# A change to a kernel

A Trainium2 kernel in Tile. Each change is traced through the code before it is run; then its result is given, and at the end why.

## The inputs

From the reference program:

~~~python
D_MODEL = 1024
BATCH = 1
SEQ = 256
DEPTH = 2
N_MIXERS = 2
N_A = (DEPTH + 1) // 2
N_B = DEPTH // 2
SSM_EXPAND = 2
D_INNER = SSM_EXPAND * D_MODEL
SSM_HEAD_DIM = 64
SSM_HEADS = D_INNER // SSM_HEAD_DIM
SSM_GROUPS = 8
SSM_HPG = SSM_HEADS // SSM_GROUPS
SSM_STATE = 128
CONV_K = 4
CONV_DIM = D_INNER + 2 * SSM_GROUPS * SSM_STATE
SSM_IN_DIM = D_INNER + CONV_DIM + SSM_HEADS
NORM_GROUP = D_INNER // SSM_GROUPS
CHUNK = 128
DT_MIN = 0.001
DT_MAX = 0.1
MLA_HEADS = 16
Q_LORA = 384
KV_LORA = 256
QK_NOPE = 64
QK_ROPE = 32
V_DIM = 64
QK_DIM = QK_NOPE + QK_ROPE
MLA_IN_DIM = Q_LORA + KV_LORA + QK_ROPE
ROPE_THETA = 10000.0
Q_BLOCK = 128
D_FF = 2816
EPS = 1e-6
kernel_name = "hybrid_ssd_mla_macaron_trunk"
~~~

The reference program's inputs, by name, type and shape:

~~~text
x: float32 [1, 256, 1024]
positions: int32 [1, 256]
norm_w: float32 [2, 3, 1024]
ffn_w_gate: float32 [2, 2, 1024, 2816]
ffn_w_up: float32 [2, 2, 1024, 2816]
ffn_w_down: float32 [2, 2, 2816, 1024]
ssm_w_in: float32 [1, 1024, 6176]
ssm_conv_w: float32 [1, 4, 4096]
ssm_conv_b: float32 [1, 4096]
ssm_dt_bias: float32 [1, 32]
ssm_a_log: float32 [1, 32]
ssm_d: float32 [1, 32]
ssm_norm_w: float32 [1, 2048]
ssm_w_out: float32 [1, 2048, 1024]
mla_w_in: float32 [1, 1024, 672]
mla_q_a_norm: float32 [1, 384]
mla_kv_a_norm: float32 [1, 256]
mla_w_q_b: float32 [1, 384, 1536]
mla_w_kv_b: float32 [1, 256, 2048]
mla_q_norm: float32 [1, 96]
mla_k_norm: float32 [1, 96]
mla_w_out: float32 [1, 1024, 1024]
~~~

## The kernel

This version passes the check below. Parts that the changes do not touch are left out, as marked.

~~~python
import math
from contextlib import ExitStack
import numpy as np
import concourse.bass as bass
import concourse.tile as tile
from concourse import mybir
from concourse._compat import with_exitstack
F32 = mybir.dt.float32
F32R = mybir.dt.float32r
BF16 = mybir.dt.bfloat16
I32 = mybir.dt.int32
AF = mybir.ActivationFunctionType
ALU = mybir.AluOpType
AX = mybir.AxisListType
PSUM = bass.MemoryType.PSUM
P = 128
T = 256
NB = T // P
D = 1024
KD = D // P
FF = 2816
KF = FF // P
DI = 2048
HD = 64
NH = 32
NG = 8
KC = 4
EPS = 1e-6
QL, KVL, NOPE, ROPE, VD, MH = 384, 256, 64, 32, 64, 16
QK = NOPE + ROPE
UNIT = 8
NARROW = 32
THETA = 10000.0
AHEAD, SPLIT = 4, 5
S_NW, S_CW, S_CB, S_DS, S_SN, S_QA, S_KA = 0, 48, 176, 208, 224, 240, 243
S_DTB, S_AL, S_QN, S_KN, S_QC, S_KC, S_END = 245, 309, 373, 469, 565, 566, 567
C_ID, C_U, C_TM, C_NEG, C_IF, C_END = 0, 128, 256, 384, 512, 528
def unit_sizes():
    def cut(n):
        return [UNIT] * (n // UNIT) + ([n % UNIT] if n % UNIT else [])
    ffn = cut(KF * KD * 2) + cut(KD * KF)
    narrow = [KD * NARROW // P]
    ssm = narrow + [UNIT] * 64
    mla = cut(KD * 5) + narrow + ([8] + [6, 3] * 2 + [8]) * 2 + cut(64)
    before = ffn + ssm + ffn + ffn
    return before + mla + ffn, len(ffn), len(before)
SIZES, SSM0, MLA0 = unit_sizes()
HALVED = KD // 2
POOL_UNITS = [MLA0 + n for n in range(18, 26)]
EARLY = (MLA0 + 6, MLA0 + 11, MLA0 + 12, MLA0 + 17)
EARLY_BC = tuple(SSM0 + n for n in range(1, 5))
class Stream:
    def __init__(self, nc, wpool, src):
        self.nc, self.pool, self.src = nc, wpool, src
        self.sizes = SIZES
        self.offs = [0]
        for n in self.sizes:
            self.offs.append(self.offs[-1] + n * P * P)
        self.raw, self.parts = {}, {}
        self.loaded = self.split = 0
        self.unit, self.pos = 0, 0
        self.tc, self.behind = None, None
        self.limit = len(SIZES)
    def load(self, upto):
        while self.loaded < min(upto, len(self.sizes)):
# ... lines 66 to 70 left out
            t = self.pool.tile([P, UNIT * P], F32, tag="raw", name="raw", bufs=AHEAD)
            src = self.src[self.offs[u] : self.offs[u + 1]].rearrange("(p c) -> p c", p=P)
            for c in self.pieces(u):
                if u < HALVED:
                    next(self.beside)
                self.nc.sync.dma_start(t[:, c], src[:, c])
            self.raw[u] = t
            self.loaded += 1
    def pieces(self, u, count=1):
        n = self.sizes[u] * P
        w = n // (2 if u < HALVED else count)
        return [slice(c, c + w) for c in range(0, n, w)]
    def cut(self, upto):
        while self.split < min(upto, len(self.sizes)):
# ... lines 85 to 89 left out
            self.load(u + 1)
            raw = self.raw.pop(u)
            self.split += 1
            if self.sizes[u] == KD * NARROW // P:
                t = self.pool.tile([P, UNIT * P], F32R, tag="whi", name="whi", bufs=SPLIT)
# ... lines 95 to 102 left out
            hi = self.pool.tile([P, UNIT * P], F32R, tag="whi", name="whi", bufs=SPLIT)
            lo = self.pool.tile([P, UNIT * P], F32R, tag="wlo", name="wlo", bufs=SPLIT)
# ... lines 105 to 107 left out
            for c in self.pieces(u, 4 if u in POOL_UNITS else 1):
                ins = eng.tensor_tensor(
                    out=lo[:, c], in0=raw[:, c], in1=hi[:, c].bitcast(F32), op=ALU.subtract
                )
                if u in POOL_UNITS and self.behind is not None:
                    self.tc.add_manual_dep(
                        ins.ins, self.behind.ins.name,
                        mybir.DependencyInfo(
                            mybir.DependencyClass.Sync, mybir.DependencyReason.DATA
                        ),
                        reason="the port that DVE and Pool share",
                    )
            self.parts[u] = (hi, lo)
    def early(self, pool, u, tags=None):
        n = self.sizes[u] * P
        raw = self.pool.tile([P, UNIT * P], F32, tag="raw", name="raw", bufs=AHEAD)
# ... lines 124 to 126 left out
        if tags is None:
            hi = pool.tile([P, n], F32R, tag=f"hi{u}", name=f"hi{u}", bufs=1)
            lo = pool.tile([P, n], F32R, tag=f"lo{u}", name=f"lo{u}", bufs=1)
        else:
            hi, lo = (
                pool.tile([P, n], F32R, tag=t, name=f"{w}{u}", bufs=b)
                for w, (t, b) in zip(("hi", "lo"), tags)
            )
        self.nc.scalar.copy(hi, raw[:, :n])
        eng = self.nc.gpsimd if tags is None else self.nc.vector
        eng.tensor_tensor(
            out=lo, in0=raw[:, :n], in1=hi.bitcast(F32), op=ALU.subtract
        )
        self.parts[u] = (hi, lo)
    def ahead(self):
        self.load(self.unit + SPLIT)
        self.cut(min(self.unit + SPLIT - 1, self.limit))
    def narrow(self):
        assert self.pos == 0
        self.ahead()
        self.unit += 1
        return self.parts.pop(self.unit - 1)
    def next(self, n=1):
        if self.pos == 0:
            self.ahead()
        hi, lo = self.parts[self.unit]
        s = slice(self.pos * P, (self.pos + n) * P)
        self.pos += n
        assert self.pos <= self.sizes[self.unit]
        if self.pos == self.sizes[self.unit]:
            self.parts.pop(self.unit)
            self.unit, self.pos = self.unit + 1, 0
        return hi[:, s], lo[:, s]
@with_exitstack
def trunk(ctx: ExitStack, tc: tile.TileContext, xt, pos, wts, small, consts, out):
    nc = tc.nc
    cp = ctx.enter_context(tc.tile_pool(name="cp", bufs=1))
    wp = ctx.enter_context(tc.tile_pool(name="wp", bufs=4))
    sp = ctx.enter_context(tc.tile_pool(name="sp", bufs=2))
    dp = ctx.enter_context(tc.tile_pool(name="dp", bufs=1, space=bass.MemoryType.DRAM))
    psa = ctx.enter_context(tc.tile_pool(name="psa", bufs=4, space=PSUM))
    psm = ctx.enter_context(tc.tile_pool(name="psm", bufs=4, space=PSUM))
    sm = cp.tile([P, S_END], F32, name="sm")
    cst = cp.tile([P, C_END], F32, name="cst")
    x = cp.tile([P, KD, T], F32, name="x")
    xp = cp.tile([P, KD, 2, T], F32R, name="xp")
    xh, xl = xp[:, :, 0], xp[:, :, 1]
    ones = cp.tile([P, 1], F32, name="ones")
    nc.gpsimd.memset(ones, 1.0)
    used = cp.tile([P, 1], F32, name="used")
    nc.scalar.copy(used, ones)
    nw = cp.tile([P, KD], F32, name="nw")
    nc.gpsimd.dma_start(nw, small[:, S_NW : S_NW + KD])
    def load_x():
        for d in range(KD):
            yield nc.sync.dma_start(x[:, d], xt[:, d])
    ws = Stream(nc, wp, wts)
    ws.tc = tc
    ws.beside = load_x()
    ws.load(HALVED)
    ident = cst[:, C_ID : C_ID + P]
    mhalf = cp.tile([P, 32], F32, name="mhalf")
    nc.gpsimd.memset(mhalf, -0.5)
    def acc_ps():
        return psa.tile([P, 2 * T], F32, tag="acc", name="acc")
    def misc_ps():
        return psm.tile([P, 2 * T], F32, tag="misc", name="misc")
    def mm3(o, w, h, l, start, stop):
        nc.tensor.matmul(o, w[0], h, start=start, stop=False)
        nc.tensor.matmul(o, w[0], l, start=False, stop=False)
        nc.tensor.matmul(o, w[1], h, start=False, stop=stop)
    def mm2(o, w, hl, start, stop):
        ops = [
            (o, w[0], hl.rearrange("p a t -> p (a t)")),
            (o[:, :T], w[1], hl[:, 0]),
        ]
        for i, (dst, a, b) in enumerate(ops if start else ops[::-1]):
            nc.tensor.matmul(dst, a, b, start=start and i == 0, stop=stop and i == 1)
    def mm_narrow(o, w, k):
        both = w[:, k].rearrange("p a c -> p (a c)")
        nc.tensor.matmul(o[: 2 * NARROW], both, xh[:, k], start=k == 0, stop=False)
        nc.tensor.matmul(o[: 2 * NARROW], both, xl[:, k], start=False, stop=k == KD - 1)
    def mm3t(o, h, l, w, start, stop):
        nc.tensor.matmul(o, h, w[0], start=start, stop=False)
        nc.tensor.matmul(o, l, w[0], start=False, stop=False)
        nc.tensor.matmul(o, h, w[1], start=False, stop=stop)
    def two_part(hi, lo, src):
        nc.scalar.copy(hi, src)
        nc.vector.tensor_tensor(out=lo, in0=src, in1=hi.bitcast(F32), op=ALU.subtract)
    def scaled_parts(hi, lo, src, w):
        nc.scalar.activation(hi, src, AF.Copy, scale=w)
        nc.vector.scalar_tensor_tensor(
            out=lo, in0=src, scalar=w, in1=hi.bitcast(F32), op0=ALU.mult, op1=ALU.subtract
        )
    def add_square(acc, src, first):
        if first:
            nc.gpsimd.tensor_tensor(out=acc, in0=src, in1=src, op=ALU.mult)
            return
        sq = sp.tile([P, T], F32, tag="sq", name="sq")
        nc.gpsimd.tensor_tensor(out=sq, in0=src, in1=src, op=ALU.mult)
        nc.gpsimd.tensor_tensor(out=acc, in0=acc, in1=sq, op=ALU.add)
    def rs_col(acc, n, ps=None, by_act=False):
        ps = misc_ps() if ps is None else ps
        for b in range(NB):
            nc.tensor.matmul(
                ps[:, b : b + 1], acc[:, b * P : (b + 1) * P], ones, start=True, stop=True
            )
        v = sp.tile([P, NB], F32, tag="rsv", name="rsv")
        if by_act:
            nc.scalar.activation(v, ps[:, :NB], AF.Copy, scale=1.0 / n, bias=EPS)
        else:
            nc.vector.tensor_scalar(
                out=v, in0=ps[:, :NB], scalar1=1.0 / n, scalar2=EPS, op0=ALU.mult, op1=ALU.add
            )
        r = sp.tile([P, NB], F32, tag="rsc", name="rsc", bufs=4)
        nc.gpsimd.tensor_tensor(out=r, in0=v, in1=mhalf[:, :NB], op=ALU.pow)
        return r
    def spread(r, ps=None):
        ps = misc_ps() if ps is None else ps
        for b in range(NB):
            nc.tensor.transpose(
                ps[:, b * P : (b + 1) * P], r[:, b : b + 1].broadcast_to([P, P]), ident
            )
        return ps
    tabled = []
    def in_turn(ins):
        if tabled:
            tc.add_manual_dep(
                ins.ins, tabled[-1].ins.name,
                mybir.DependencyInfo(
                    mybir.DependencyClass.NoSync, mybir.DependencyReason.DATA
                ),
                reason="order of tables",
            )
        tabled.append(ins)
    accs = {}
    def use_x(n, d):
        if n is None:
            nc.sync.dma_start(out[:, d], x[:, d])
            return
        w = sm[:, S_NW + n * KD + d : S_NW + n * KD + d + 1] if n else nw[:, d : d + 1]
        scaled_parts(xh[:, d], xl[:, d], x[:, d], w)
        if n == 0:
            return
        if d == 0:
            accs[n] = sp.tile([P, T], F32, tag="xsq", name="xsq")
        add_square(accs[n], x[:, d], d == 0)
    def make_rs(n, half=False):
        ps = spread(rs_col(accs.pop(n), D))
        rs = sp.tile([P, T], F32, tag="rs", name="rs")
        nc.vector.tensor_copy(rs, ps[:, :T])
        if not half:
            return rs, None
        rh = sp.tile([P, T], F32, tag="rh", name="rh", bufs=1)
        nc.scalar.mul(rh, ps[:, :T], 0.5)
        return rs, rh
    def pair(ap, n=2):
        return ap.unsqueeze(1).broadcast_to([P, n, T])
    def wide(ap):
        return ap.rearrange("p (a t) -> p a t", t=T)
    def ffn(n, nxt, early=()):
        early = list(early)
        with tc.tile_pool(name="fp", bufs=2) as fp:
            ap = fp.tile([P, KF, 2, T], F32R, name="ap", bufs=1)
            def both(ps, tag):
                t = fp.tile([P, T], F32, tag=tag, name=tag)
                nc.scalar.copy(t, ps[:, T:])
                nc.vector.tensor_tensor(out=t, in0=ps[:, :T], in1=t, op=ALU.add)
                return t
            def gated(q, pg, pu):
                g = both(pg, "g")
                u = both(pu, "u")
                nc.vector.tensor_tensor(out=g, in0=g, in1=rs, op=ALU.mult)
                s = fp.tile([P, T], F32, tag="s", name="s")
                in_turn(nc.scalar.activation(s, g, AF.Silu))
                nc.vector.tensor_tensor(out=u, in0=u, in1=s, op=ALU.mult)
                two_part(ap[:, q, 0], ap[:, q, 1], u)
            ps = [misc_ps(), acc_ps(), misc_ps(), acc_ps()]
            for k in range(KD):
                for o in ps:
                    mm2(o, ws.next(), xp[:, k], k == 0, k == KD - 1)
            if n == 0:
                nc.sync.dma_start(cst, consts)
                nc.sync.dma_start(sm, small)
                sq = fp.tile([P, KD, T], F32, name="x2", bufs=1)
                for h in (slice(0, 4), slice(4, 8)):
                    nc.scalar.activation(sq[:, h], x[:, h], AF.Square)
                for h in (4, 2, 1):
                    nc.vector.tensor_tensor(
                        out=sq[:, :h], in0=sq[:, :h], in1=sq[:, h : 2 * h], op=ALU.add
                    )
                accs[n] = sq[:, 0]
            rs, rh = make_rs(n, True)
            for j in range(2):
                gated(j, ps[2 * j], ps[2 * j + 1])
            for q in range(2, KF):
                pg, pu = misc_ps(), acc_ps()
                for k in range(KD):
                    mm2(pg, ws.next(), xp[:, k], k == 0, k == KD - 1)
                    mm2(pu, ws.next(), xp[:, k], k == 0, k == KD - 1)
                gated(q, pg, pu)
                if early and q % 4 == 0:
                    ws.early(*early.pop(0))
            assert not early
            for d in range(KD):
                ps = acc_ps()
                y = fp.tile([P, T], F32, tag="y", name="y")
                if d < KD - 1:
                    for k in range(KF):
                        mm2(ps, ws.next(), ap[:, k], k == 0, k == KF - 1)
                    nc.scalar.copy(y, ps[:, T:])
                    nc.vector.tensor_tensor(out=y, in0=ps[:, :T], in1=y, op=ALU.add)
                    nc.vector.tensor_tensor(out=y, in0=y, in1=rh, op=ALU.mult)
                else:
                    for k in range(KF):
                        mm3(ps[:, :T], ws.next(), ap[:, k, 0], ap[:, k, 1], k == 0, k == KF - 1)
                    nc.vector.tensor_tensor(out=y, in0=ps[:, :T], in1=rh, op=ALU.mult)
                nc.vector.tensor_tensor(out=x[:, d], in0=x[:, d], in1=y, op=ALU.add)
                use_x(nxt, d)
    def ssm(n, nxt, sep):
        with tc.tile_pool(name="mp", bufs=2) as mp:
            U = cst[:, C_U : C_U + P]
            ups = [mp.tile([P, 2, KC - 1 + T], F32, name=f"up{i}", bufs=1) for i in range(2)]
            for u in ups:
                nc.gpsimd.memset(u[:, :, : KC - 1], 0.0)
            count = [0]
            def proj(o):
                for k in range(KD):
                    mm3(o, ws.next(), xh[:, k], xl[:, k], k == 0, k == KD - 1)
            def conv(ps, tiles, dst):
                up = ups[count[0] % 2]
                count[0] += 1
                nc.vector.tensor_tensor(
                    out=up[:, :, KC - 1 :], in0=wide(ps), in1=pair(rs), op=ALU.mult
                )
                a = mp.tile([P, 2, T], F32, tag="ca", name="ca")
                b = mp.tile([P, 2, T], F32, tag="cb", name="cb")
                def w(t, k):
                    return sm[:, S_CW + t * KC + k : S_CW + t * KC + k + 1]
                for j, t in enumerate(tiles):
                    nc.scalar.activation(
                        a[:, j], up[:, j, 0:T], AF.Identity,
                        bias=sm[:, S_CB + t : S_CB + t + 1], scale=w(t, 0),
                    )
                    nc.scalar.activation(b[:, j], up[:, j, 1 : 1 + T], AF.Copy, scale=w(t, 1))
                for j in range(2):
                    nc.gpsimd.tensor_tensor(out=a[:, j], in0=a[:, j], in1=b[:, j], op=ALU.add)
                for k in (2, 3):
                    for j, t in enumerate(tiles):
                        nc.vector.scalar_tensor_tensor(
                            out=a[:, j], in0=up[:, j, k : k + T], scalar=w(t, k), in1=a[:, j],
                            op0=ALU.mult, op1=ALU.add,
                        )
                in_turn(nc.scalar.activation(dst, a, AF.Silu))
            st, outs = {}, []
            def proj_ps():
                return misc_ps() if outs else acc_ps()
            def stage_bc(g, pb=None):
                if pb is None:
                    pb = proj_ps()
                    proj(pb[:, :T])
                proj(pb[:, T:])
                bc = mp.tile([P, 2, T], F32, tag="bc", name="bc", bufs=4)
                conv(pb, (16 + g, 24 + g), bc)
                st[g, "bc"] = bc
            pd, pb = acc_ps(), acc_ps()
            wd = ws.narrow()
            for k in range(KD):
                mm_narrow(pd[:, :T], wd, k)
                mm3(pb[:, :T], ws.next(), xh[:, k], xl[:, k], k == 0, k == KD - 1)
            rs, _ = make_rs(n)
            dtr = mp.tile([2 * NH, T], F32, tag="row", name="dtr", bufs=1)
            nc.vector.tensor_tensor(
                out=dtr, in0=pd[: 2 * NH, :T], in1=rs[: 2 * NH], op=ALU.mult
            )
            stage_bc(0, pb)
            def small_tile(name, w=2 * NH):
                return mp.tile([P, w], F32, name=name, bufs=1)
            ps = misc_ps()
            for b in range(NB):
                nc.tensor.transpose(
                    ps[:, b * 2 * NH : (b + 1) * 2 * NH], dtr[:, b * P : (b + 1) * P],
                    ident[: 2 * NH, : 2 * NH],
# ... lines 410 to 448 left out
            def sums():
                ps = misc_ps()
                ones_p = ones.broadcast_to([P, P])
                nc.tensor.matmul(ps[:, : 2 * NH], U, dta, start=True, stop=False)
                nc.tensor.matmul(ps[:, NH : 2 * NH], ones_p, dta[:, :NH], start=False, stop=True)
                bias = small_tile("bias")
                nc.vector.tensor_scalar_mul(bias, ps[:, : 2 * NH], -1.0)
                ps = misc_ps()
                nc.tensor.matmul(ps[:NH, :P], dta[:, :NH], U, start=True, stop=True)
                nc.tensor.matmul(ps[:NH, P:T], dta[:, NH:], U, start=True, stop=False)
                nc.tensor.matmul(ps[:NH, P:T], dta[:, :NH], ones_p, start=False, stop=True)
                ac = mp.tile([NH, T], F32, tag="row", name="ac", bufs=1)
                nc.scalar.copy(ac, ps[:NH, :T])
                acd = dp.tile([NH, T], F32, name="acd")
                nc.sync.dma_start(acd, ac)
                return bias, acd
            def stage_a(g):
                bc = st.pop((g, "bc"))
                ps = misc_ps()
                nc.tensor.matmul(ps[:, :T], bc[:, 0, :P], bc[:, 1], start=True, stop=True)
                nc.tensor.matmul(
                    ps[:, T : T + P], bc[:, 0, P:], bc[:, 1, P:], start=True, stop=True
                )
                cb = mp.tile([P, 3 * P], F32, tag="cbm", name="cbm")
                nc.scalar.copy(cb, ps[:, : 3 * P])
                acb = sep.tile([P, 4, T], F32, tag="acb", name="acb", bufs=2)
                nc.sync.dma_start(
                    acb, acd[4 * g : 4 * g + 4].unsqueeze(0).broadcast_to([P, 4, T])
                )
                mask = cst[:, C_TM : C_TM + P].unsqueeze(1).broadcast_to([P, 4, P])
                acm = mp.tile([P, 4, P], F32, tag="acm", name="acm")
                nc.vector.tensor_tensor(
                    out=acb[:, :, :P], in0=acb[:, :, :P], in1=mask, op=ALU.add
                )
                nc.vector.tensor_tensor(out=acm, in0=acb[:, :, P:], in1=mask, op=ALU.add)
                ms = []
                for hp in range(2):
                    dec = sep.tile([P, 2, 3 * P], F32, tag="dec", name="dec", bufs=6)
                    for j in range(2):
                        h = 4 * g + 2 * hp + j
                        in_turn(nc.scalar.activation(
                            dec[:, j, :T], acb[:, 2 * hp + j], AF.Exp, bias=bias[:, h : h + 1]
                        ))
                        in_turn(nc.scalar.activation(
                            dec[:, j, T:], acm[:, 2 * hp + j], AF.Exp,
                            bias=bias[:, NH + h : NH + h + 1],
                        ))
                    nc.vector.tensor_tensor(
                        out=dec, in0=dec,
                        in1=cb.unsqueeze(1).broadcast_to([P, 2, 3 * P]),
                        op=ALU.mult,
                    )
                    ms.append(dec)
                st[g, "m"] = ms
            def stage_t(g):
                xs = st[g, "x"]
                ps = misc_ps()
                for b in range(NB):
                    for j in range(2):
                        nc.tensor.transpose(
                            ps[:, (2 * b + j) * P : (2 * b + j + 1) * P],
                            xs[:, j, b * P : (b + 1) * P], ident,
                        )
                xd = mp.tile([P, NB, 4, HD], F32, tag="xd", name="xd")
                nc.vector.tensor_tensor(
                    out=xd, in0=ps.rearrange("p (b h c) -> p b h c", b=NB, h=4),
                    in1=dt.rearrange("p (b h) -> p b h", b=NB)[:, :, 4 * g : 4 * g + 4]
                    .unsqueeze(3).broadcast_to([P, NB, 4, HD]),
                    op=ALU.mult,
                )
                st[g, "xd"] = xd
            def stage_y(g):
                xs, zs, xd, ms = (st.pop((g, k)) for k in ("x", "z", "xd", "m"))
                ps = misc_ps()
                for hp in range(2):
                    for j in range(2):
                        o = ps[j * HD : (j + 1) * HD, hp * T : (hp + 1) * T]
                        nc.tensor.matmul(
                            o, xd[:, 0, 2 * hp + j], ms[hp][:, j, :T], start=True, stop=False
                        )
                        nc.tensor.matmul(
                            o[:, P:], xd[:, 1, 2 * hp + j], ms[hp][:, j, T:],
                            start=False, stop=True,
                        )
                y = mp.tile([P, 2, T], F32, tag="tmp", name="y", bufs=3)
                for j in range(2):
                    t = 2 * g + j
                    nc.vector.scalar_tensor_tensor(
                        out=y[:, j], in0=xs[:, j], scalar=sm[:, S_DS + t : S_DS + t + 1],
                        in1=ps[:, j * T : (j + 1) * T], op0=ALU.mult, op1=ALU.add,
                    )
                gt = mp.tile([P, 2, T], F32, tag="gt", name="gt")
                sq = mp.tile([P, 2, T], F32, tag="tmp", name="sq2", bufs=3)
                for j in range(2):
                    nc.gpsimd.tensor_tensor(
                        out=gt[:, j], in0=y[:, j], in1=zs[:, j], op=ALU.mult
                    )
                nc.scalar.activation(sq, gt, AF.Square)
                nc.gpsimd.tensor_tensor(out=sq[:, 0], in0=sq[:, 0], in1=sq[:, 1], op=ALU.add)
                st[g, "g"], st[g, "q"] = gt, sq[:, 0]
            def stage_n(g, ps=None):
                st[g, "r"] = rs_col(st.pop((g, "q")), 2 * P, ps, True)
            def stage_o(g, ps=None):
                gt = st.pop((g, "g"))
                ps = spread(st.pop((g, "r")), ps)
                gn = mp.tile([P, 2, T], F32, tag="tmp", name="gn", bufs=3)
                for j in range(2):
                    t = 2 * g + j
                    nc.vector.scalar_tensor_tensor(
                        out=gn[:, j], in0=gt[:, j], scalar=sm[:, S_SN + t : S_SN + t + 1],
                        in1=ps[:, :T], op0=ALU.mult, op1=ALU.mult,
                    )
                yh = mp.tile([P, 2, T], F32R, tag="yh", name="yh", bufs=3)
                yl = mp.tile([P, 2, T], F32R, tag="yl", name="yl", bufs=3)
                two_part(yh, yl, gn)
                st[g, "y"] = yh, yl
            def stage_out(g, d0=0, d1=KD):
                yh, yl = st[g, "y"]
                if not outs:
                    outs.extend(acc_ps() for _ in range(KD // 2))
                for d in range(d0, d1):
                    o = outs[d // 2][:, d % 2 * T : (d % 2 + 1) * T]
                    for k in range(2):
                        mm3(
                            o, ws.next(), yh[:, k], yl[:, k],
                            g == 0 and d % 2 == 0 and k == 0,
                            g == NG - 1 and d % 2 == 1 and k == 1,
                        )
                    if g == NG - 1 and d % 2 == 1:
                        both = x[:, d - 1 : d + 1]
                        nc.vector.tensor_tensor(
                            out=both, in0=both, in1=wide(outs[d // 2]), op=ALU.add
                        )
                        use_x(nxt, d - 1)
                        use_x(nxt, d)
            def stage_x(g):
                px = proj_ps()
                proj(px[:, :T])
                proj(px[:, T:])
                xs = mp.tile([P, 2, T], F32, tag="xs", name="xs", bufs=3)
                conv(px, (2 * g, 2 * g + 1), xs)
                st[g, "x"] = xs
            def stage_z(g):
                pz = proj_ps()
                proj(pz[:, :T])
                proj(pz[:, T:])
                zt = mp.tile([P, 2, T], F32, tag="tmp", name="zt", bufs=3)
                nc.vector.tensor_tensor(out=zt, in0=wide(pz), in1=pair(rs), op=ALU.mult)
                zs = mp.tile([P, 2, T], F32, tag="zs", name="zs", bufs=3)
                in_turn(nc.scalar.activation(zs, zt, AF.Silu))
                st[g, "z"] = zs
            def stage_on(g):
                ps = misc_ps()
                if g > 2:
                    stage_o(g - 3, ps)
                stage_n(g - 2, ps[:, T:])
            stage_bc(1)
            last = NG - 1
            for g in range(NG):
                stage_x(g)
                if g == 0:
                    bias, acd = sums()
                if g > 1:
                    stage_on(g)
                stage_z(g)
                if g:
                    stage_y(g - 1)
                stage_a(g)
                if g + 2 < NG:
                    stage_bc(g + 2)
                if g == last:
                    break
                stage_t(g)
                if g > 2:
                    stage_out(g - 3)
            with tc.manual_schedule(engines={mybir.EngineType.PE}):
                stage_out(last - 3, 0, 3)
                stage_t(last)
                stage_out(last - 3, 3, 5)
                stage_on(last + 1)
                stage_out(last - 3, 5, 8)
                stage_y(last)
                stage_out(last - 2, 0, 4)
                stage_o(last - 1)
                stage_out(last - 2, 4, 8)
                stage_n(last)
                stage_out(last - 1, 0, 3)
                stage_o(last)
                stage_out(last - 1, 3, 8)
                stage_out(last)
    def angles():
        pi_ = cp.tile([P, NB], I32, name="pi_")
        nc.gpsimd.dma_start(pi_, pos)
        pt = cp.tile([P, NB], F32, name="pt")
        nc.vector.tensor_copy(pt, pi_)
        ang = cp.tile([P, NB, 16], F32, name="ang")
        for b in range(NB):
            nc.vector.tensor_scalar_mul(ang[:, b], cst[:, C_IF : C_IF + 16], pt[:, b : b + 1])
        tn = cp.tile([P, NB, 16], F32, name="tn")
        big = 1.5 * 2.0**23
        nc.vector.tensor_scalar(
            out=tn, in0=ang, scalar1=1.0 / (2 * math.pi), scalar2=big,
            op0=ALU.mult, op1=ALU.add,
        )
        nc.vector.tensor_scalar_add(tn, tn, -big)
        c1 = 6.28125
        c2 = float(np.float32(np.round((2 * math.pi - c1) * 2**21) / 2**21))
        c3 = 2 * math.pi - c1 - c2
        for c in (c1, c2, c3):
            nc.vector.scalar_tensor_tensor(
                out=ang, in0=tn, scalar=-c, in1=ang, op0=ALU.mult, op1=ALU.add
            )
        lim = float(np.nextafter(np.float32(math.pi), np.float32(0)))
        nc.vector.tensor_scalar(
            out=ang, in0=ang, scalar1=lim, scalar2=-lim, op0=ALU.min, op1=ALU.max
        )
        sn = cp.tile([P, NB, 16], F32, name="sn")
        cs = cp.tile([P, NB, 16], F32, name="cs")
        nc.scalar.activation(sn, ang, AF.Sin)
        nc.scalar.activation(cs, ang, AF.Sin, scale=0.5)
        nc.vector.scalar_tensor_tensor(
            out=cs, in0=cs, scalar=-2.0, in1=cs, op0=ALU.mult, op1=ALU.mult
        )
        nc.vector.tensor_scalar_add(cs, cs, 1.0)
        def gained(name, w):
            out = []
            for j, (tab, o) in enumerate(((cs, 0), (sn, 16), (cs, 16), (sn, 0))):
                t = cp.tile([P, NB, 16], F32, name=f"{name}{j}")
                nc.gpsimd.tensor_tensor(
                    out=t, in0=tab, in1=w[:, o : o + 16].unsqueeze(1).broadcast_to([P, NB, 16]),
                    op=ALU.mult,
                )
                out.append(t)
            return out
# ... lines 683 to 686 left out
    def mla(n, nxt, ep):
        with tc.tile_pool(name="lp", bufs=2) as lp:
            def one(name, shape, dt=F32):
                return lp.tile(shape, dt, name=name, bufs=1)
# ... lines 691 to 708 left out
            def latent(i, ps):
                lat = lp.tile([P, T], F32, tag="lat", name="lat", bufs=3)
                nc.vector.tensor_tensor(out=lat, in0=ps, in1=rs, op=ALU.mult)
                c = S_QA + i if i < 3 else S_KA + i - 3
                scaled_parts(lh[:, i], ll[:, i], lat, sm[:, c : c + 1])
                key = "q" if i < 3 else "kv"
                if i in (0, 3):
                    accs[key] = sp.tile([P, T], F32, tag="xsq", name="xsq")
                add_square(accs[key], lat, i in (0, 3))
            def proj():
                ps = acc_ps()
                for k in range(KD):
                    mm3(ps[:, :T], ws.next(), xh[:, k], xl[:, k], k == 0, k == KD - 1)
                return ps
            p3, p4 = acc_ps(), acc_ps()
            for k in range(KD):
                a = (xh[:, k], xl[:, k], k == 0, k == KD - 1)
                mm3(p3[:, :T], ws.next(), *a)
                mm3(p4[:, :T], ws.next(), *a)
            rs, _ = make_rs(n)
            latent(3, p3[:, :T])
            latent(4, p4[:, :T])
            latent(0, proj()[:, :T])
            latent(1, proj()[:, :T])
            rkv = rs_col(accs.pop("kv"), KVL)
            latent(2, proj()[:, :T])
            pr_ = acc_ps()
            wr = ws.narrow()
            for k in range(KD):
                mm_narrow(pr_[:, :T], wr, k)
# ... lines 739 to 763 left out
            def rope(dst, src, nh, tabs):
                a, b = src[:, :, :, :16], src[:, :, :, 16:]
                ts = []
                for j, (part, tab) in enumerate(zip((a, b, b, a), tabs)):
                    t = lp.tile([P, NB, 8, 16], F32, tag=f"ro{j}", name="ro", bufs=1)[:, :, :nh]
# ... lines 769 to 779 left out
            def keys(i, ss):
                w = [ws.next(4), ws.next(4)]
                for b in range(NB):
                    ps = acc_ps()
# ... lines 784 to 789 left out
                    sq = lp.tile([P, 8, NOPE], F32, tag="ksq", name="ksq")
                    nc.scalar.activation(sq, wide_ps, AF.Square, scale=rkv[:, b : b + 1])
                    nc.vector.tensor_reduce(out=ss[:, b, :8], in_=sq, axis=AX.X, op=ALU.add)
            def queries(c, ss, o0, nq):
                w = [ws.next(3) for _ in range(3)]
                for b in range(NB):
                    ps = acc_ps()
# ... lines 797 to 804 left out
                    sq = lp.tile([P, 4, QK], F32, tag="qsq", name="qsq")
                    nc.scalar.activation(sq, wide_ps, AF.Square, scale=rq[:, b : b + 1])
                    for o, (c0, c1) in enumerate(((0, NOPE), (NOPE, QK))):
                        s0 = o0 + o * nq
                        nc.vector.tensor_reduce(
                            out=ss[:, b, s0 : s0 + 4], in_=sq[:, :, c0:c1], axis=AX.X,
                            op=ALU.add,
                        )
            def normed(name, ss, hk, hq):
# ... lines 814 to 820 left out
                def scaled(s0, a):
                    return nc.vector.tensor_tensor(
                        out=a, in0=a,
                        in1=r[:, :, s0 : s0 + a.shape[2]].unsqueeze(3)
                        .broadcast_to(list(a.shape)),
                        op=ALU.mult,
                    )
# ... lines 828 to 832 left out
                yield first
                ws.behind = scaled(nk, qc[:, :, q0:q1, :NOPE])
                yield ws.behind
            def values_of(i):
                w = [ws.next(4), ws.next(4)]
                for b in range(NB):
                    ps = acc_ps()
                    t = slice(b * P, (b + 1) * P)
                    for k in range(2):
                        mm3t(ps, lh[:, 3 + k, t], ll[:, 3 + k, t], w[k], k == 0, k == 1)
                    nc.scalar.activation(
                        vt[:, b, i * 512 : (i + 1) * 512], ps, AF.Copy, scale=rkv[:, b : b + 1]
                    )
            def to_heads(dst, src, h0, w=None):
                ps = misc_ps()
                for h in range(2):
                    for b in range(NB):
                        o = (2 * h + b) * P
                        nc.tensor.transpose(ps[:QK, o : o + P], src[:, b, h0 + h], ident)
                wide_ps = ps[:QK].rearrange("p (h t) -> p h t", h=2)
                if w is None:
                    nc.scalar.copy(dst, wide_ps)
                else:
                    nc.scalar.activation(dst, wide_ps, AF.Copy, scale=w)
            rq = rs_col(accs.pop("q"), QL)
            ps = misc_ps()
            for b in range(NB):
                nc.tensor.transpose(
                    ps[:, b * 2 * ROPE : (b + 1) * 2 * ROPE], kr0[:, b * P : (b + 1) * P],
                    ident[: 2 * ROPE, : 2 * ROPE],
# ... lines 863 to 886 left out
            values_of(0)
            ws.limit = MLA0 + 18
            steps = normed("c", ss[2], (8, 16), (8, 16))
            def second(h):
# ... lines 891 to 895 left out
                if 0 < h < 5:
                    step = next(steps)
                    if h > 1:
                        tc.add_manual_dep(
                            step.ins, done[h - 2].ins.name,
                            mybir.DependencyInfo(
                                mybir.DependencyClass.NoSync, mybir.DependencyReason.DATA
                            ),
                            reason="order of VectorE",
                        )
                if h == 5:
                    ws.limit = len(SIZES)
                    ws.cut(MLA0 + 21)
            def scores(h, qT, kT):
                ps = misc_ps()
                i = h % 2
                nc.tensor.matmul(ps[:, :T], qT[:, i, P:], kT[:, i], start=True, stop=False)
                nc.tensor.matmul(
                    ps[:, T : T + P], qT[:, i, :P], kT[:, i, :P], start=False, stop=False
                )
                nc.tensor.matmul(ps[:, P : T + P], idb, neg.rearrange("p a c -> p (a c)"), start=False, stop=True)
                mx = lp.tile([P, NB], F32, tag="mx", name="mx", bufs=4)
                sums = lp.tile([P, NB], F32, tag="sums", name="sums", bufs=4)
                pr = lp.tile([P, 3 * P], F32, tag="pr", name="pr", bufs=4)
                for b, sl in ((0, slice(T, 3 * P)), (1, slice(0, T))):
                    nc.vector.tensor_reduce(
                        out=mx[:, b : b + 1], in_=ps[:, sl], axis=AX.X, op=ALU.max, negate=True
                    )
                    nc.scalar.activation(
# ... lines 925 to 928 left out
                for b, sl in ((0, slice(T, 3 * P)), (1, slice(0, T))):
                    last = nc.vector.tensor_scalar_mul(pr[:, sl], pr[:, sl], sums[:, b : b + 1])
                return pr, last
            def turned(pr):
                ps = misc_ps()
                for i, o in enumerate((1, 2, 0)):
                    nc.tensor.transpose(
                        ps[:, o * P : (o + 1) * P], pr[:, i * P : (i + 1) * P], ident
                    )
                pT = lp.tile([P, 3 * P], F32, tag="pT", name="pT", bufs=4)
                nc.vector.tensor_copy(pT, ps[:, : 3 * P])
                return pT
            heads = []
            def values(i, pT):
                ps = acc_ps()
                for c, b, q in ((slice(0, T), 0, slice(0, T)), (slice(P, T), 1, slice(T, 3 * P))):
                    for j in range(2):
                        h = 2 * i + j
                        nc.tensor.matmul(
                            ps[j * VD : (j + 1) * VD, c], vt[:, b, h * VD : (h + 1) * VD],
                            pT[j][:, q], start=b == 0, stop=b == 1,
                        )
                if i % 4 == 0:
                    u = (EARLY[0], EARLY[2])[i // 4]
                    heads.append([
                        ep.tile([P, 4, T], F32R, tag=f"{n}{u}", name=f"o{n}", bufs=1)
# ... lines 955 to 958 left out
            def out_half(i, d):
                ps = acc_ps()
                for k in range(4):
                    oh, ol = heads[i]
                    mm3(ps[:, :T], ws.next(), oh[:, k], ol[:, k], k == 0, k == 3)
                nc.vector.tensor_tensor(out=x[:, d], in0=x[:, d], in1=ps[:, :T], op=ALU.add)
                if i == 1:
                    use_x(nxt, d)
            qTs, prs, pTs, done = {}, {}, {}, {}
            def turn_heads(h):
                kT = lp.tile([QK, 2, T], F32, tag="kT", name="kT", bufs=2)
                to_heads(kT, kc, h, wc)
                qT = lp.tile([QK, 2, T], F32, tag="qT", name="qT", bufs=2)
                to_heads(qT, qc, h)
                qTs[h // 2] = qT, kT
            turn_heads(0)
            for h in range(MH + 4):
# ... lines 976 to 979 left out
                if 0 <= h - 2 < MH:
                    pTs[h - 2] = turned(prs.pop(h - 2))
                if 0 <= h - 4 < MH and h % 2:
                    values((h - 5) // 2, [pTs.pop(h - 5), pTs.pop(h - 4)])
                second(h)
                if 0 <= h - 12 < KD:
# ... lines 986 to 988 left out
    ps = misc_ps()
    for i in range(10):
        nc.tensor.matmul(
            ps[:, :P], ones.broadcast_to([P, P]), ones.broadcast_to([P, P]), start=True, stop=True
        )
    for d in range(KD):
# ... lines 995 to 999 left out
    for i, (f, n) in enumerate(plan):
        nxt = n + 1 if i + 1 < len(plan) else None
        if i == 0:
            sep = early.enter_context(tc.tile_pool(name="sep", bufs=1))
# ... lines 1004 to 1009 left out
        elif i == 3:
            ep = early.enter_context(tc.tile_pool(name="ep", bufs=1))
# ... lines 1012 to 1019 left out
def tiles_of(w):
    k, m = w.shape
    return w.reshape(k // P, P, m // P, P).transpose(0, 2, 1, 3)
def packed_weights(a):
    seq = []
    def add(ts):
        seq.append(np.ascontiguousarray(ts.reshape(-1, P, P)))
    def ffn(i, j):
        g, u = tiles_of(a["ffn_w_gate"][i, j]), tiles_of(a["ffn_w_up"][i, j])
        gu = np.stack([g, u])
        add(gu[:, :, :2].transpose(1, 2, 0, 3, 4))
        add(gu[:, :, 2:].transpose(2, 1, 0, 3, 4))
        add(tiles_of(a["ffn_w_down"][i, j]).transpose(1, 0, 2, 3))
    def by_column(w):
        add(tiles_of(w).transpose(1, 0, 2, 3))
    def by_pair(w0, w1):
        add(np.stack([tiles_of(w0)[:, 0], tiles_of(w1)[:, 0]], 1))
    def narrow(w):
        w = w.reshape(KD, P, NARROW).transpose(1, 0, 2).reshape(P, KD * NARROW)
        add(w.reshape(P, -1, P).transpose(1, 0, 2))
# ... lines 1040 to 1043 left out
    def bc(g):
        by_column(wb[:, P * g : P * g + P])
        by_column(wc[:, P * g : P * g + P])
    def out(g):
        by_column(a["ssm_w_out"][0][256 * g : 256 * g + 256])
# ... lines 1049 to 1078 left out
    tiles = np.concatenate(seq)
# ... lines 1080 to 1088 left out
def packed_small(a):
    def cols(v):
        return v.reshape(-1, P).T
    def rows(v):
        return np.broadcast_to(v.reshape(1, -1), (P, v.size))
    def headed(v):
        return np.concatenate([v, v[: P - v.size]]).reshape(P, 1)
    conv = a["ssm_conv_w"][0].reshape(KC, 32, P).transpose(2, 1, 0).reshape(P, 32 * KC)
    parts = [
# ... lines 1098 to 1100 left out
        rows(np.tile(a["ssm_dt_bias"][0], 2)), rows(np.tile(a["ssm_a_log"][0], 2)),
# ... lines 1102 to 1107 left out
def constants():
    i = np.arange(P)
    upper = (i[:, None] <= i[None, :]).astype(np.float32)
    out = np.zeros((P, C_END), np.float32)
    out[:, C_ID : C_ID + P] = np.eye(P)
    out[:, C_U : C_U + P] = upper
    out[:, C_TM : C_TM + P] = np.where(i[:, None] > i[None, :], -1e30, 0.0)
    out[:, C_NEG : C_NEG + P] = np.where(i[None, :] > i[:, None], -1e30, 0.0)
    inv = 1.0 / (THETA ** (np.arange(0, ROPE, 2, dtype=np.float32) / np.float32(ROPE)))
    out[:, C_IF : C_IF + 16] = inv.astype(np.float32)[None]
    return out
def kernel(**inputs):
# ... lines 1120 to 1129 left out
    }
    nc = bacc.Bacc("TRN2", target_bir_lowering=False, num_devices=1)
    args = [
        nc.dram_tensor(n, v.shape, mybir.dt.from_np(v.dtype), kind="ExternalInput").ap()
        for n, v in arrays.items()
    ]
    args.append(nc.dram_tensor("out", (P, KD, T), F32, kind="ExternalOutput").ap())
    with tile.TileContext(nc, schedule_with_timeline_sim=True) as tc:
        trunk(tc, *args)
    r = run_bass_kernel_spmd(nc, [arrays], core_ids=[0])
# ... lines 1140 to 1142 left out
~~~

## The check

Each version is built for the chip and then run in the instruction-level simulator with its race detector on. The run must end, and the outputs must be finite and agree with the reference within bounds. A version can fail by a data race, a semaphore race, a deadlock, NaN or inf, wrong values, a read of memory that it has not written, or a refusal by the build. The simulator fills memory that was never written with NaN and refuses most reads of bytes that still belong to an earlier tile. Tile gives a tile its slot at its first write; tiles of one tag take their slots in the order in which the code first writes them, while other ready work may be reordered; a deadlock over slots is found when the kernel is built.

## Change 1, to the kernel above

~~~diff
--- before.py
+++ after.py
@@ -194,7 +194,7 @@
     def mm3(o, w, h, l, start, stop):
         nc.tensor.matmul(o, w[0], h, start=start, stop=False)
         nc.tensor.matmul(o, w[0], l, start=False, stop=False)
-        nc.tensor.matmul(o, w[1], h, start=False, stop=stop)
+        return nc.tensor.matmul(o, w[1], h, start=False, stop=stop)
     def mm2(o, w, hl, start, stop):
         ops = [
             (o, w[0], hl.rearrange("p a t -> p (a t)")),
@@ -225,12 +225,22 @@
         sq = sp.tile([P, T], F32, tag="sq", name="sq")
         nc.gpsimd.tensor_tensor(out=sq, in0=src, in1=src, op=ALU.mult)
         nc.gpsimd.tensor_tensor(out=acc, in0=acc, in1=sq, op=ALU.add)
-    def rs_col(acc, n, ps=None, by_act=False):
+    def not_ahead(ins, of):
+        if of is not None:
+            tc.add_manual_dep(
+                ins.ins, of.ins.name,
+                mybir.DependencyInfo(
+                    mybir.DependencyClass.NoSync, mybir.DependencyReason.DATA
+                ),
+                reason="order of TensorE",
+            )
+    def rs_col(acc, n, ps=None, by_act=False, behind=None):
         ps = misc_ps() if ps is None else ps
         for b in range(NB):
-            nc.tensor.matmul(
+            ins = nc.tensor.matmul(
                 ps[:, b : b + 1], acc[:, b * P : (b + 1) * P], ones, start=True, stop=True
             )
+            not_ahead(ins, behind)
         v = sp.tile([P, NB], F32, tag="rsv", name="rsv")
         if by_act:
             nc.scalar.activation(v, ps[:, :NB], AF.Copy, scale=1.0 / n, bias=EPS)
@@ -241,12 +251,13 @@
         r = sp.tile([P, NB], F32, tag="rsc", name="rsc", bufs=4)
         nc.gpsimd.tensor_tensor(out=r, in0=v, in1=mhalf[:, :NB], op=ALU.pow)
         return r
-    def spread(r, ps=None):
+    def spread(r, ps=None, behind=None):
         ps = misc_ps() if ps is None else ps
         for b in range(NB):
-            nc.tensor.transpose(
+            ins = nc.tensor.transpose(
                 ps[:, b * P : (b + 1) * P], r[:, b : b + 1].broadcast_to([P, P]), ident
             )
+            not_ahead(ins, behind)
         return ps
     tabled = []
     def in_turn(ins):
@@ -350,9 +361,10 @@
             for u in ups:
                 nc.gpsimd.memset(u[:, :, : KC - 1], 0.0)
             count = [0]
+            newest = [None]
             def proj(o):
                 for k in range(KD):
-                    mm3(o, ws.next(), xh[:, k], xl[:, k], k == 0, k == KD - 1)
+                    newest[0] = mm3(o, ws.next(), xh[:, k], xl[:, k], k == 0, k == KD - 1)
             def conv(ps, tiles, dst):
                 up = ups[count[0] % 2]
                 count[0] += 1
@@ -547,10 +559,10 @@
                 nc.gpsimd.tensor_tensor(out=sq[:, 0], in0=sq[:, 0], in1=sq[:, 1], op=ALU.add)
                 st[g, "g"], st[g, "q"] = gt, sq[:, 0]
             def stage_n(g, ps=None):
-                st[g, "r"] = rs_col(st.pop((g, "q")), 2 * P, ps, True)
+                st[g, "r"] = rs_col(st.pop((g, "q")), 2 * P, ps, True, newest[0])
             def stage_o(g, ps=None):
                 gt = st.pop((g, "g"))
-                ps = spread(st.pop((g, "r")), ps)
+                ps = spread(st.pop((g, "r")), ps, newest[0])
                 gn = mp.tile([P, 2, T], F32, tag="tmp", name="gn", bufs=3)
                 for j in range(2):
                     t = 2 * g + j
@@ -608,9 +620,9 @@
                 stage_x(g)
                 if g == 0:
                     bias, acd = sums()
+                stage_z(g)
                 if g > 1:
                     stage_on(g)
-                stage_z(g)
                 if g:
                     stage_y(g - 1)
                 stage_a(g)
@@ -624,10 +636,9 @@
             with tc.manual_schedule(engines={mybir.EngineType.PE}):
                 stage_out(last - 3, 0, 3)
                 stage_t(last)
-                stage_out(last - 3, 3, 5)
+                stage_out(last - 3, 3, 8)
+                stage_y(last)
                 stage_on(last + 1)
-                stage_out(last - 3, 5, 8)
-                stage_y(last)
                 stage_out(last - 2, 0, 4)
                 stage_o(last - 1)
                 stage_out(last - 2, 4, 8)
~~~

### Trace

1. The hunks in diff order.
 - `mm3` now returns its third matmul instruction. No buffer changes.
 - `not_ahead` is new. `rs_col` and `spread` take `behind`, and each of their two TensorE instructions gets a NoSync edge from it. They still write the `misc` tile or slice passed in.
 - `spread` is edited in the same way for its transposes.
 - `newest = [None]` is added in `ssm`, and `proj` stores the last matmul there.
 - `stage_n` and `stage_o` pass `newest[0]`. They touch tags `rsv`, `rsc`, `tmp`, `yh`, `yl`, `gt`.
 - In the loop, `stage_z(g)` moves in front of `stage_on(g)`. This affects tags `misc`/`acc`, `tmp`, `zs`.
 - In the tail, `stage_out(last - 3, 3, 5)` and `(5, 8)` merge, and `stage_y(last)` now precedes `stage_on(last + 1)`. This affects tags `misc`, `tmp`, `gt`, `xs`, `zs`.

2. Return value and helper. Do other callers break on `mm3`'s return? `mm3` was called as a statement everywhere, so a returned value is ignored. `not_ahead` uses `tc.add_manual_dep(ins.ins, of.ins.name, ...)`, the argument form `in_turn` has. Calls such as `rs_col(accs.pop(n), D)` and `spread(rs_col(...))` leave `behind=None`, and `if of is not None` skips the edge. Positional order in `rs_col(st.pop((g, "q")), 2 * P, ps, True, newest[0])` matches `acc, n, ps, by_act, behind`. In `spread(st.pop((g, "r")), ps, newest[0])` it matches `r, ps, behind`. Closed.

3. `newest[0]`. Is it ever None or later than its user? `stage_bc(0, pb)` calls `proj(pb[:, T:])` before the loop, so it is set. At iteration g it is the last matmul of `stage_z(g)`, which is traced before `stage_on(g)`. In the tail no `proj` runs; the value is the last matmul of `stage_z(7)`, since at g=7 `if g + 2 < NG` is false. Each edge points from an earlier to a later TensorE instruction, so the edges alone form no cycle. MATMULs start and complete in program order as the Trainium skill's TensorE page states, so an edge without a semaphore carries the order on that engine.

4. Loop, weight order. Does moving `stage_z` change which weight block is read? `stage_on` contains no `ws.next`; the sequence x, z, bc, out of `ws.next` calls is unchanged. In the tail the merged `stage_out(last - 3, 3, 8)` takes the same d=3..7 in order, and `stage_y` takes none. Closed.

5. Loop, tag `tmp` with bufs=3. Middle trip g=5, new order of first writes: zt(5), gn(2), y(4), sq(4). The tile before is sq(3) from `stage_y(3)` at g=4, preceded by y(3), preceded by gn(1).
 - With sq(3) in slot 0: zt(5) takes slot 1 (old gn(1), read by `two_part` at g=4).
 - gn(2) takes slot 2 (old y(3), read by the gt multiply).
 - y(4) can take slot 0, old sq(3), last read by `stage_n(3)` inside `stage_on(5)`, traced earlier.
 - sq(4) can then take slot 1, old zt(5), read by the Silu.
 Every release precedes the need. At g=2, zt(2) is followed directly by y(1), since `stage_o` is skipped, and `stage_n(0)` has read sq(0) before. Closed.

6. Loop, tag `gt` with bufs=2. gt(g-1) is written in `stage_y(g-1)` at trip g and replaces gt(g-3), whose last reader is gn in `stage_o(g-3)` inside `stage_on(g)`, earlier in the same trip. At g=7: `stage_on(7)` does `stage_o(4)`, then `stage_y(6)` writes gt(6) over gt(4). On leaving the loop gt(5) and gt(6) are live.

7. Loop, `misc` with bufs=4 after `outs` holds the four `acc` tiles (g≥4). Order: px, pz, on, y, a, (bc), t. pz reuses the tile four back, stage_a's of trip g-1, freed by `nc.scalar.copy(cb, ...)`. The on tile reuses bc's, freed by the conv multiply. Those readers do not need `stage_on(g)`, so the edge behind pz gives no cycle. Closed for the loop.

8. Tail, `gt`. The new order is `stage_out(4, 3, 8)`, `stage_y(7)`, `stage_on(8)`. `stage_on(8)` performs `stage_o(5)` and `stage_n(6)`. Can `stage_y(7)` get a `gt` slot? Its `gt = mp.tile([P, 2, T], F32, tag="gt", name="gt")` is the third live one: gt(5) and gt(6) fill both slots by step 6. gt(7) must take gt(5)'s slot, and gt(5)'s remaining readers are the two `scalar_tensor_tensor(out=gn[:, j], in0=gt[:, j], ...)` of `stage_o(5)`, which now come after. The previous order had `stage_on(last + 1)` first, so gt(5) was free by then.

9. Can the scheduler dodge this by running `stage_o(5)` first? The Pool multiply into gt(7) would simply wait, and the DVE gn(5) might go ahead. But gn(5) has tag `tmp`, as do y(7) and sq(7). First writes of one tag follow code order: y(7), sq(7), gn(5). sq(7) is written by `nc.scalar.activation(sq, gt, AF.Square)`, which reads gt(7). The ring is:
 - gt(7)'s first write needs gt(5) released.
 - That release needs gn(5) to have read gt(5).
 - gn(5)'s first write comes after sq(7)'s.
 - sq(7) needs gt(7) written.
 Nothing in the ring can start.

10. Does a second ring exist? `tmp` slots at the end: zt(7) 0, gn(4) 1, y(6) 2, sq(6) 0, y(7) 1, sq(7) 2, gn(5) 0. gn(5) therefore needs sq(6) released, whose reader is `rs_col` in `stage_n(6)`, later in the same `stage_on(8)`. Those matmuls write `ps[:, T:]`, the same bank from which gn(5) reads `ps[:, :T]`; same-bank pairs of two engines within a tile are serialized in code order, so `rs_col` follows gn(5). That closes another ring by itself.

11. Remaining tail places. `stage_y(7)` still has xs, zs, xd and ms available: xd since `stage_t(7)` ran before it, and xs, zs and ms from the loop. Its matmuls on the manually ordered TensorE need no `gt`, so they can finish and do not alter the rings. `yh`/`yl` order 5, 6, 7 is unchanged.

12. Weighing. The helper edges and the loop reorder close. The tail swap leaves gt(7) waiting for a slot that only a later reader frees, while that reader waits behind sq(7) in the `tmp` rotation. This holds on every schedule and is met when slots are assigned during the build, before any value is computed. The forecast is a deadlock over slots.

Verdict before the run: it deadlocks (chance of passing: 3 in 100).

### Result

The version deadlocked.

~~~text
DeadlockException: Deadlock detected!
Tile whi_4737 (needed by I-4739, InstTensorCopy from kernel.py::107) is waiting for a slot of tag 'whi' (without tag= or offset=, a tile's tag is its name) of pool 'wp' (bufs=5); all of that tag's slots are held by whi_4467, whi_4559, whi_4596, whi_4660, whi_4700.
Tile raw_4856 (needed by I-4857, InstDMACopy from kernel.py::76) is waiting for a slot of tag 'raw' (without tag= or offset=, a tile's tag is its name) of pool 'wp' (bufs=4); all of that tag's slots are held by raw_4698, raw_4735, raw_4775, raw_4805.
Tile gt_4636 (needed by I-4638, InstTensorTensor from kernel.py::555) is waiting for a slot of tag 'gt' (without tag= or offset=, a tile's tag is its name) of pool 'mp' (bufs=2); all of that tag's slots are held by gt_4263, gt_4527.
If the tiles on a line above must be live at the same time, raise bufs= for their tag or give some of them another tag.
  line 1148, in kernel: with tile.TileContext(nc, schedule_with_timeline_sim=True) as tc:
~~~

## Trying a fix

Steps 8 and 9 found it: gt_4636, first written by I-4638, is gt(7); gt_4263 and gt_4527 are gt(5) and gt(6). `stage_on(last + 1)` must precede `stage_y(last)`; step 10's second ring makes a third `gt` buffer insufficient.

~~~diff
--- before.py
+++ after.py
@@ -638,6 +638,6 @@
                 stage_t(last)
                 stage_out(last - 3, 3, 8)
+                stage_on(last + 1)
                 stage_y(last)
-                stage_on(last + 1)
                 stage_out(last - 2, 0, 4)
                 stage_o(last - 1)
~~~

gn(5) reads gt(5) before gt(7) is needed. In `tmp`, gn(5) takes gn(4)'s slot, y(7) takes y(6)'s and sq(7) takes sq(6)'s, after `stage_n(6)` has read it. No buffer is added, and the merged `stage_out`, the helper edges and the loop order stay. The waits on `whi` and `raw` should go with the ring. The remaining risk is a fault of the loop order or the NoSync edges that this deadlock hid. Chance of passing: 90 in 100.

The patched version passed the check.

The pass confirms that `stage_on(last + 1)` before `stage_y(last)` cures the ring; the patched version was not run on a chip. It takes back the tail's new `stage_y` order and keeps the merged `stage_out`. The cause's "makes a third `gt` buffer insufficient" is false: with gt(7) placed, y(7)'s slot comes free for gn(5). So "must precede" is too strict as well: the order is one way to break the ring, and a third buffer, which was not run, is another by the code. "gn(5) takes gn(4)'s slot" assumes a fixed rotation; any free slot serves. The edges and loop swap were not tested alone.

## Why change 1 failed

The deciding rule is that Tile gives a slot at the first write and keeps the first writes of one tag in code order. The message confirms the wait for `gt`; the link through `tmp` is read from the code. Before the change `stage_on(last + 1)` stood in front of `stage_y(last)`, so gn(5) was written ahead of sq(7).

On a chip. The build stops while the instructions are being ordered, so no program exists and nothing reaches a chip.

The trace in hindsight. The forecast was right, and by the real cause; steps 8 and 9 decided it.

Step 10 is false in "That closes another ring by itself". Slots come from a free pool, so gn(5) need not wait for sq(6): it takes whichever `tmp` slot comes free first. y(7) is freed by the multiply into gt(7), so without the `gt` wait gn(5) would get that slot. This wait depends on the first ring, and the message lists no `tmp` tile.

Step 7 names the reused `misc` tiles rightly only for g = 5 and 6. At g = 4 the trip before took its bc tile from `acc`, and at g = 7 the trip before had no `stage_bc`. Counted four back, pz then meets the tile of `stage_y` and the on tile that of `stage_a`. Their readers do not need `stage_on(g)` either, so its conclusion stands.

The patched version keeps the `not_ahead` edges and the loop swap, and its pass agrees with the trace's finding that they close.

To carry over. When a change moves a stage ahead of another, list for each tag the tile that the moved stage must evict, find its last reader, and check whether that reader waits, through a shared tag, its data or an engine's order, for work that needs the tile which is to take the slot.
